# A change to a kernel

A Trainium2 kernel in raw Bass. Each change is traced through the code before it is run; then its result is given, and at the end why.

## The inputs

From the reference program:

~~~python
D_MODEL = 1024
BATCH = 1
SEQ = 256
DEPTH = 2
GRID_W = 64
HEAD_DIM = 128
ATTN_WIDTH = D_MODEL
N_HEADS = ATTN_WIDTH // HEAD_DIM
N_KV_HEADS = 2
GROUP = N_HEADS // N_KV_HEADS
KV_WIDTH = N_KV_HEADS * HEAD_DIM
Q_BLOCK = 128
ROPE_THETA = 10000.0
ROPE_HALF = HEAD_DIM // 2
POOL_WINDOWS = (2, 4, 8, 16)
N_POOL_GROUPS = 4
POOL_WIDTH = D_MODEL // 2
POOL_GROUP_DIM = POOL_WIDTH // N_POOL_GROUPS
IN_COLS = ATTN_WIDTH + 2 * KV_WIDTH + POOL_WIDTH + 2 * D_MODEL
N_PEER_HEADS = 8
PEER_QUERY_DIM = 512
SUBKEY_DIM = PEER_QUERY_DIM // 2
N_KEYS = 128
N_EXPERTS = N_KEYS * N_KEYS
PEER_TOPK = 16
TOKEN_BLOCK = 128
N_ADA = 6
EPS = 1e-6
DEPTH_2 = 4
N_MIXERS = 3
HEAD_DIM_2 = 64
ROT_DIM = HEAD_DIM_2 // 4
ROPE_THETA_2 = 500000.0
NORM_EPS = 1e-6
D_FF = 4 * D_MODEL
DIFF_HEADS = D_MODEL // (2 * HEAD_DIM_2)
DIFF_QK_WIDTH = DIFF_HEADS * 2 * HEAD_DIM_2
DIFF_V_DIM = 2 * HEAD_DIM_2
DIFF_IN = 2 * DIFF_QK_WIDTH + DIFF_HEADS * DIFF_V_DIM
DENSE_Q_BLOCK = 128
MOBA_TOPK = 3
def setup_inputs(seed=0):
    out = dict(first_inputs(seed))
    for name, value in second_inputs(seed + 1).items():
        if name != "x":
            out[name + "_2"] = value
    return out
def setup_inputs(seed=0):
    import zlib
    import numpy as np
    out = dict(_drawn_inputs(seed))
    spreads = {}
    factors = {'q_norm_w': 8.0,
     'k_norm_w': 8.0,
     'pool_scale': 2.972,
     'mlp_norm_g_2': 3.204,
     'diff_lam_q2_2': 4.059,
     'diff_subln_g_2': 3.852,
     'swa_b_in_2': 25.668,
     'swa_sinks_2': 18.377,
     'final_norm_g_2': 7.86}
    for name, (base, spread) in spreads.items():
        noise = np.random.default_rng([zlib.crc32(name.encode()), seed]).standard_normal(out[name].shape)
        drawn = base * np.exp(spread * noise) if base else spread * noise
        out[name] = __import__('jax').numpy.asarray(drawn.astype(out[name].dtype))
    for name, factor in factors.items():
        out[name] = (out[name] * factor).astype(out[name].dtype)
    return out
~~~

## The kernel

This version passes the check below. Parts that the changes do not touch are left out, as marked.

~~~python
from contextlib import ExitStack
import concourse.bass as bass
import numpy as np
from concourse import mybir
F32 = mybir.dt.float32
F32R = mybir.dt.float32r
I32 = mybir.dt.int32
U32 = mybir.dt.uint32
ALU = mybir.AluOpType
ACT = mybir.ActivationFunctionType
AX = mybir.AxisListType.X
P = 128
D = 1024
S = 256
NT = S // P
KC = D // P
UC = 512
RING = 4
RING2 = 2
NPC = 4
DEPTH = 2
EPS = 1e-6
N_ADA = 6
HD1 = 128
NQ1, NKV1 = 8, 2
NPG = 4
PH = 8
NKEY = 128
NEXP = NKEY * NKEY
TOPK = 16
GB = 8
NSET = 4
SETROWS = TOPK // NSET
VLAG = 2
LANDED = 16 * PH * NT * TOPK // GB
VLANDED = 16 * SETROWS * PH * NT
DEPTH2 = 4
HD2 = 64
ROT = 16
D_FF = 4096
SWA_IN = 1280
IN_UNITS = [(n * UC, UC) for n in range(6)]
SWA_UNITS = [(D, 256), (0, UC), (UC, 256), (UC + 256, 256)]
POOL_WINDOWS = (2, 4, 8, 16)
CONSTS = [("ident", 128), ("cos", 128), ("sin", 128), ("zero", 512), ("causal", 512),
          ("band", 512), ("pool", 2048), ("inv", 8), ("iota", 16),
          ("m32", 128), ("g16", 16), ("m8", 128)]
COFF = {}
CW = 0
for _n, _w in CONSTS:
    COFF[_n] = (CW, CW + _w)
    CW += _w
CRES = COFF["m8"][0]
def const_table():
    t = np.zeros((P, CW), np.float32)
    def put(name, a):
        lo, hi = COFF[name]
        t[:, lo:hi] = a.reshape(P, hi - lo)
    put("ident", np.eye(P, dtype=np.float32))
    tok = np.arange(S)
    inv1 = (1.0 / (np.float32(10000.0) ** (np.arange(0, 64, 2, dtype=np.float32) / np.float32(64)))).astype(np.float32)
    ang = np.stack([(tok // 64).astype(np.float32)[:, None] * inv1,
                    (tok % 64).astype(np.float32)[:, None] * inv1], 1)
    for name, f in (("cos", np.cos), ("sin", np.sin)):
        a = f(ang.astype(np.float64)).astype(np.float32).reshape(NT, P, 64)
# ... lines 66 to 160 left out
def program(nc, T, out):
    with ExitStack() as ctx:
# ... lines 163 to 183 left out
        vbuf = sb("vbuf", [P, GB, D])
# ... lines 185 to 202 left out
        vals = sb("vals", [P, 2, TOPK])
        idxu = sb("idxu", [P, 2, TOPK], U32)
        idxf = sb("idxf", [P, 2, TOPK])
        posu = sb("posu", [P, 3, TOPK], U32)
        posfl = sb("posfl", [P, 4, TOPK])
        base_f = sb("base_f", [P, 1])
        tops = sb("tops", [P, 4, TOPK])
        nmx = sb("nmx", [P, 4, 1])
        smax = sb("score_max", [P, 2, NT])
        eidx = sb("eidx", [P, 4, TOPK], U32)
        hdot = sb("hdot", [P, 4, TOPK])
        gel = sb("gel", [P, 4, TOPK])
        eg = sb("eg", [P, 4, TOPK])
        ers = sb("ers", [P, 4, 2])
        actw = sb("actw", [P, 4, TOPK])
# ... lines 218 to 232 left out
        wst = rowb[:, 0, :].rearrange("p (b g c) -> p b g c", b=2, g=TOPK)
# ... lines 234 to 238 left out
        eidxT = small[:, 3 * P:3 * P + 4 * TOPK].bitcast(U32).rearrange("p (b n) -> p b n", b=4)
# ... lines 240 to 264 left out
        def idx_at(cb):
            return psS[:, 0, 32 * (cb % 2):32 * (cb % 2) + TOPK]
# ... lines 267 to 305 left out
        s_wide = sem("wide_params_loaded")
# ... lines 307 to 309 left out
        mix_ld = [sem(f"next_mix_slot_loaded{i}") for i in range(2)]
        s_par = sem("params_loaded")
        s_poolw = sem("pool_weights_loaded")
        ld = [sem(f"ring_slot_loaded{i}") for i in range(RING)]
        x_ready = sem("x_ready")
        n_sq = sem("norm_squares")
        n_rec = sem("norm_reciprocal")
        n_rstd = sem("norm_rstd")
# ... lines 318 to 348 left out
        sk_ld = [sem(f"sub_keys_loaded{i}") for i in range(2)]
# ... lines 350 to 356 left out
        u_ld = [sem(f"u_rows_landed{i}") for i in range(GB)]
        v_ld = [sem(f"v_set_landed{i}") for i in range(NSET)]
# ... lines 359 to 373 left out
        xr_ready = sem("token_rows_in_psum")
        h_ready = sem("expert_dots_ready")
        gate_ready = sem("router_exp_ready")
        gelu_ready = sem("gelu_ready")
        rl_done = sem("relu_done")
        a_done = sem("mlp_act_ready")
        hi_ready = sem("piece_high_ready")
        lo_ready = sem("piece_low_ready")
        pc_used = sem("piece_used")
        xh_ready = sem("xT_high_ready")
        xf_ready = sem("first_xT_ready")
        xl_ready = sem("first_xT_low_ready")
        lo3_ready = sem("last_piece_low_ready")
        hd_sq = sem("head_squares_summed")
        gate_read = sem("first_gate_rows_read")
        sq_done = sem("relu_squared")
        ahi_done = sem("act_high_ready")
        lam_e = sem("lambda_exponents")
        lam_x = sem("lambda_exps")
        rope_arg = sem("rope_args_ready")
        rope_cs = sem("rope_tables_ready")
        dchain = sem("dve_step")
        achain = sem("act_step")
        pchain = sem("pool_step")
        s_out = sem("output_stored")
        arrive = sem("layer_arrived")
        go = sem("layer_go")
        waits_met = sem("waits_met")
        cleared = [ld, sk_ld, mix_ld, [s_par, s_wide, s_poolw, x_ready, n_sq, n_rec, n_rstd,
                   xn_ready, tr_done, tr_used, lin_done, lin_used, p_tr, p_col, s_ada,
                   acc_ready, qk_ready, hn_sq, hn_rs, sc_done, sc_used, sm_max,
                   ex_done, pn_done, pt_copied, pt_done, pv_done, pv_used, pl_mm, pl_cp, tok_ready,
                   merged_ready, x0_ready, rec0_ready, rstd0_ready, ps0_done, ps0_used, sk_done, sk_used, q_done, q_used, ps_done, ps_used,
                   idx_ready, u_free, v_free, h_ready, xr_ready, gate_ready, gelu_ready,
                   s_m8, ri_ready, it_done, it_used, rw_ready, wt_done, wst_ready,
                   rl_done, a_done, hi_ready, lo_ready, pc_used, xh_ready, xf_ready, xl_ready, lo3_ready, hd_sq, gate_read,
                   achain]]
        def wait_loop(eng, s, value, alone=False):
            eng.wait_ge(s, value)
            if alone and not isinstance(value, int):
                eng.sem_inc(waits_met, 1)
        def layer_end(eng, l):
            eng.sem_inc(arrive, 1)
            wait_loop(eng, go, l + 1)
        block = ctx.enter_context(nc.Block())
        @block.sync
        def _(sp):
            def unit(u, src, *free):
                slot, _ = UNIT_AT[u]
                if free:
                    sp.wait_ge(*free)
                    if free[0] is lo_ready:
                        sp.wait_ge(lo3_ready, free[1] // 3)
                sp.dma_start((raw_unit(slot) if u[0] == "in" or u in FIRST_ADA else ring[:, slot, :, :].rearrange("p k n -> p (k n)"))
                             .rearrange("p (k n) -> p k n", k=KC), src).then_inc(ld[slot], 16)
            def cols_of(w, lo, n):
                return w.rearrange("(k p) n -> p k n", p=P)[:, :, lo:lo + n]
# ... lines 431 to 443 left out
            for l in range(DEPTH):
                sp.dma_start(prow[0:48, :], T["ada_b"][l].rearrange("(r j) -> r j", j=P)).then_inc(s_par, 16)
                sp.dma_start(prow[48:56, :], T["norm_mix_w"][l].rearrange("(r j) -> r j", j=P)).then_inc(s_par, 16)
                sp.dma_start(prow[56:64, :], T["norm_ffn_w"][l].rearrange("(r j) -> r j", j=P)).then_inc(s_par, 16)
                sp.dma_start(prow[64:72, :], T["c"].rearrange("a (r j) -> (a r) j", j=P)).then_inc(s_par, 16)
                sp.dma_start(prow[72:76, :], T["pool_scale"][l].rearrange("(r j) -> r j", j=P)).then_inc(s_par, 16)
# ... lines 450 to 460 left out
                sp.dma_start(wrow[:, 0, :], T["q_norm_w"][l].rearrange("(a d) -> a d", a=1).to_broadcast([P, HD1])).then_inc(s_wide, 16)
                sp.dma_start(wrow[:, 1, :], T["k_norm_w"][l].rearrange("(a d) -> a d", a=1).to_broadcast([P, HD1])).then_inc(s_wide, 16)
                sp.dma_start(mixw[:, :, :], T["pool_mix_w"][l].rearrange("g c d -> c g d")).then_inc(s_wide, 16)
# ... lines 464 to 467 left out
                for g in range(2):
                    lo = (3 * g + 2) * D
                    sp.dma_start(rowb[:, g, :], T["ada_b"][l][lo:lo + D].rearrange("(a d) -> a d", a=1).to_broadcast([P, D])).then_inc(s_wide, 16)
# ... lines 471 to 483 left out
                sp.dma_start(poolw, T["w_pool_o"][l].rearrange("(k p) n -> p k n", p=P)).then_inc(s_poolw, 16)
                unit(("w", 0), cols_of(T["w_out"][l], 0, UC), lin_done, 8)
                unit(("w", 1), cols_of(T["w_out"][l], UC, UC))
                def query_load(h, j, first):
# ... lines 488 to 491 left out
                    sp.dma_start(ring[:, j, :, :], cols_of(T["w_query"][l], h * UC, UC)
                                 if isinstance(h, int) else
                                 T["w_query"][l].rearrange("(k p) (h n) -> h p k n", p=P, n=UC)[h]).then_inc(ld[j], 16)
                def keys_load(h, j, first):
                    if not first:
                        wait_loop(sp, sk_done, h - 1)
                    sp.dma_start((pr if first else skn)[:, j, :, :], T["sub_keys"][l].rearrange("h q n d -> h n q d")[h]).then_inc(sk_ld[j], 16)
                def mix_load(n, *free):
                    sp.wait_ge(*free)
                    for t in range(2):
                        sp.dma_start(mix_at[n % 2][t], cols_of(T["ada_w"][1 - l], n * UC, UC)[:, 4 * t:4 * t + 4, :]).then_inc(mix_ld[n % 2], 16)
# ... lines 503 to 515 left out
                with sp.Fori(1, PH // 2) as hp:
                    for j in range(2):
                        query_load(2 * hp + j, j, False)
                        keys_load(2 * hp + j, j, False)
                sp.wait_ge(v_free, NSET * 2 * PH)
                sp.dma_start(ring[:, 0, :, :], cols_of(T["w_in"][l + 1] if l + 1 < DEPTH else T["diff_w_in_2"][0], 0, UC)).then_inc(in0_ld, 16)
                if l + 1 == DEPTH:
                    sp.wait_ge(xr_ready, 2 * PH)
                    sp.dma_start(expert_gain, T["final_norm_w"].rearrange("(a d) -> a d", a=1).to_broadcast([P, D])).then_inc(s_fin, 16)
                wait_loop(sp, arrive, 4 * l + 4, alone=True)
                for group in cleared:
# ... lines 527 to 531 left out
            for i, m in enumerate(MIXERS2):
# ... lines 533 to 541 left out
                def unit2(src, kc=KC, cols=UC):
# ... lines 543 to 546 left out
                    sp.dma_start(dst.rearrange("p (k n) -> p k n", k=kc), src).then_inc(ld[slot], 16)
# ... lines 548 to 563 left out
                with sp.Fori(0, 3) as r:
                    for k, src in enumerate((down[2 * r], up[2 * r + 2], down[2 * r + 1], up[2 * r + 3])):
# ... lines 566 to 568 left out
                        sp.dma_start(dst.rearrange("p (k n) -> p k n", k=KC if k % 2 else 4), src).then_inc(ld[at], 16)
# ... lines 570 to 577 left out
        def _(pe):
# ... lines 579 to 737 left out
            with pe.Fori(0, DEPTH) as l:
                C = Counts()
                pe.wait_ge(s_par, 80)
# ... lines 741 to 750 left out
                for n in range(8):
# ... lines 752 to 762 left out
                    if n == 5:
                        pe.wait_ge(pl_cp, 1)
                        pe.wait_ge(s_wide, 80)
# ... lines 766 to 796 left out
                for n in range(2):
                    slot, landed = UNIT_AT["o", n]
                    pe.wait_ge(ld[slot], landed)
# ... lines 800 to 825 left out
                def out_columns(u):
                    slot, landed = UNIT_AT["w", u]
                    pe.wait_ge(ld[slot], landed)
# ... lines 829 to 852 left out
                pe.wait_ge(s_poolw, 16)
# ... lines 854 to 866 left out
                def query_keys(h, j):
                    wait_loop(pe, sk_ld[j], 16 if isinstance(h, int) and h < 2 else (h - j) * 8 + 16)
                    if not (isinstance(h, int) and h == 0):
                        wait_loop(pe, ps_used, h)
                        wait_loop(pe, q_used, 2 * h)
                        wait_loop(pe, sk_used, h)
                    for q in range(2):
                        for c in range(2):
                            mm = pe.transpose(psS[:, 1, (2 * q + c) * NKEY:(2 * q + c + 1) * NKEY],
                                              (pr if isinstance(h, int) and h < 2 else skn)[:, j, q, c * P:(c + 1) * P], ident)
                    mm.then_inc(sk_done, 1)
                    wait_loop(pe, ld[j], (h - j) * 8 + 16 * (QBASE[j] + 1))
# ... lines 879 to 890 left out
                    wait_loop(pe, q_used, 2 * h + 2)
                    for t in range(NT):
                        for q in range(2):
                            for c in range(2):
                                mm = pe.matmul(psS[:, 1, (2 * t + q) * NKEY:(2 * t + q + 1) * NKEY],
                                               qTx[:, 2 * q + c, t * P:(t + 1) * P], skT[:, 2 * q + c, :],
                                               start=(c == 0), stop=(c == 1))
                    mm.then_inc(ps_done, 1)
                def indices_by_pair(c, cb):
                    wait_loop(pe, ri_ready, c + 1)
                    if isinstance(c, int) and c == 1:
                        pe.wait_ge(it_used, 1)
                    pe.matmul(idx_at(cb), rep_i[:, cb % 2, :], cst("g16"), start=True, stop=True,
                              skip_group_check=True).then_inc(it_done, 1)
                def weights_by_pair(h, j, t, ahead=True):
                    cb = NT * j + t
                    c = (h - j) * 2 + cb
                    wait_loop(pe, rw_ready, c + 1)
                    if ahead or cb < 3:
                        wait_loop(pe, it_used, c + 2)
                    pe.matmul(w_at(cb), rep_w, cst("g16"), start=True, stop=True, skip_group_check=True).then_inc(wt_done, 1)
                def expert_sum(h, j, t, ahead=True, asked=False, last=False):
                    cb = NT * j + t
                    c = (h - j) * 2 + cb
                    wait_loop(pe, wst_ready, c + 1)
# ... lines 916 to 922 stand in the diff
                                               vrow(SETROWS * s + b)[:, half * 512:(half + 1) * 512], start=False, stop=last and s == NSET - 1,
                                               skip_group_check=True)
                        if not last or t == 0:
                            mm.then_inc(v_free, 1)
                        elif s == NSET - 1:
                            mm.then_inc(last_sum, 1)
                        if asked and s < 2:
                            query_rows(h + 2, j, 2 * s)
                            query_rows(h + 2, j, 2 * s + 1)
                            if s == 1:
                                key_scores(h + 2)
                normed_rows(0, lambda g: psT[:, g, :])
                query_keys(0, 0)
                pe.wait_ge(sk_used, 1)
                pe.wait_ge(tr_used, tr1 + 4)
                first_query(0)
                tr2 = C.tr
                merged_rows(1)
                first_scores(0)
                pe.wait_ge(lin_used, lin0 + 5)
                rows_back(0)
                pe.wait_ge(lin_used, lin0 + 6)
                half_linear(2, 1, xT, KC, out_columns(0), copied_from(tr2))
                half_linear(3, 1, xT, KC, out_columns(1))
                pe.wait_ge(lin_done, lin0 + 8)
                pe.sem_inc(v_free, NSET - 1)
                indices_by_pair(0, 0)
                pe.wait_ge(tr_used, C.tr)
                normed_rows(1, lambda g: lin[:, g, :])
                C.norm += 1
                pe.wait_ge(ps0_used, 1)
                pe.wait_ge(tr_used, C.tr)
                first_query(1)
                rows_back(1)
                first_scores(1)
                query_keys(1, 1)
                pe.wait_ge(sk_done, 2)
                pe.sem_inc(v_free, 1)
                for part in range(4):
                    query_rows(1, 1, part)
                key_scores(1)
                pe.wait_ge(tr_used, C.tr)
                pe.wait_ge(lin_used, C.lin)
# ... lines 966 to 978 stand in the diff
                        expert_sum(PH - 2 + j, j, t, ahead=(j == 0), last=(j == 1))
                layer_end(pe, l)
            C = Counts(RING2)
            C.slot[0] = -1
            pe.wait_ge(s_rows, 96)
            pe.transpose(psT[:, 0, 0:80], rows2[0:80, :], ident[0:80, 0:80]).then_inc(p_tr, 1)
            pe.wait_ge(p_col, 1)
            def row_groups(C, first, used=None):
                if used is None:
                    pe.wait_ge(x_ready, 1)
                else:
                    pe.wait_ge(lin_used, used)
                for k in range(2 * first, 2 * first + 4, 2):
                    tr_group(C, [x[:, t, (k + b) * P:(k + b + 1) * P] for b in range(2) for t in range(NT)])
            def linear2(cols, tr0=None, between=None):
                for p in range(NPC):
                    if tr0 is not None:
                        pe.wait_ge(tr_used, tr0 + p + 1)
                    linear_piece(cols, p)
                    if between is not None:
                        between(p)
            def linear_piece(cols, p):
                pair = 2 * (C.lin % 2)
                if p == 0 and C.lin >= 2:
                    pe.wait_ge(lin_used, C.lin - 1)
# ... lines 1004 to 1015 left out
            for i, m in enumerate(MIXERS2):
# ... lines 1017 to 1136 left out
                with pe.Fori(0, 3) as r:
# ... lines 1138 to 1146 left out
        def _(act):
# ... lines 1148 to 1152 left out
            def norm(C, layer=None):
                if C.x:
                    act.wait_ge(x_ready, C.x)
# ... lines 1156 to 1158 left out
                for t in range(NT):
                    if t:
                        act.wait_ge(n_sq, 2 * n + 1)
                    elif n:
                        act.wait_ge(n_rstd, n)
                    if layer is not None:
                        wait_loop(act, x_done, 2 * layer + (t + 1), alone=True)
                    act.activation(tokb[:, 0, :], x[:, t, :], ACT.Square, accum_out=st[:, t:t + 1]).then_inc(n_sq, 1)
                act.wait_ge(n_rec, n + 1)
                act.activation(st[:, 4:6], st[:, 2:4], ACT.Sqrt).then_inc(n_rstd, 1)
# ... lines 1169 to 1209 left out
            with act.Fori(0, DEPTH) as l:
# ... lines 1211 to 1213 left out
                def first_high(n, p):
# ... lines 1215 to 1217 left out
                    elif p == 0:
                        act.wait_ge(ld[slot], landed)
# ... lines 1220 to 1260 left out
                def norm_row(t, ready, rec, rstd):
                    act.wait_ge(*ready)
                    act.activation(tokb[:, t, :], x[:, t, :], ACT.Square, accum_out=st[:, t:t + 1]).then_inc(n_sq, 1)
# ... lines 1264 to 1270 left out
                def query_copies(h):
                    wait_loop(act, sk_done, h + 1)
                    act.activation(skT.rearrange("p a k -> p (a k)"), psS[:, 1, :], ACT.Copy).then_inc(sk_used, 1)
                    for half in range(2):
                        wait_loop(act, q_done, 2 * h + half + 1)
                        lo = 2 - 2 * half
                        act.activation(qTx[:, lo:lo + 2, :].rearrange("p a s -> p (a s)"), psS[:, 1, :], ACT.Copy).then_inc(q_used, 1)
                def token_rows(t):
                    act.activation(x_row, tokb[:, t, :], ACT.Copy).then_inc(xr_ready, 1)
                def gate_exp(h, j, t):
                    cb = NT * j + t
                    wait_loop(act, idx_ready, (h - j) * 2 + cb + 1)
                    act.activation(eg[:, cb, :], tops[:, cb, :], ACT.Exp, bias=nmx[:, cb, :],
                                   accum_out=ers[:, cb, 0:1]).then_inc(gate_ready, 1)
                def hidden_gelu(h, j, t):
                    cb = NT * j + t
                    wait_loop(act, h_ready, ((h - j) * 2 + cb) * 16 + 16)
                    act.activation(gel[:, cb, :], hdot[:, cb, :], ACT.Gelu).then_inc(gelu_ready, 1)
                act.wait_ge(sk_done, 1)
                act.activation(skT.rearrange("p a k -> p (a k)"), psS[:, 1, :], ACT.Copy).then_inc(sk_used, 1)
                act.wait_ge(merged_ready, 4)
                first_query_copy(0)
                act.wait_ge(tr_used, 4 + 5 + 4 + 8)
                token_rows(0)
                norm_row(1, (x_ready, 1), (n_rec, 2), n_rstd)
                C.norm += 1
                C.xn += 2
                C.x += 1
# ... lines 1299 to 1313 stand in the diff
                    gate_exp(PH - 2 + j, j, 1)
                    hidden_gelu(PH - 2 + j, j, 1)
                    if j == 0:
                        token_rows(0)
                        gate_exp(PH - 1, 1, 0)
                wait_loop(act, rope_arg, l + 1)
                act.activation(cs2[:, :, :, :].rearrange("p a t f -> p (a t f)"), ang[:, 4:6, :, :].rearrange("p a t f -> p (a t f)"), ACT.Sin).then_inc(rope_cs, 1)
                layer_end(act, l)
            C = Counts(RING2)
            C.slot[0] = -1
            norm(C, DEPTH)
            C.x = 1
            def row_squares(C):
                act.wait_ge(x_ready, C.x)
                n = C.norm
                for t in range(NT):
                    if t:
                        act.wait_ge(n_sq, 2 * n + 1)
                    act.activation(tokb[:, 0, :], x[:, t, :], ACT.Square, accum_out=st[:, t:t + 1]).then_inc(n_sq, 1)
                C.norm += 1
            def row_rstd(C, i):
                act.wait_ge(n_rec, C.norm)
                act.activation(st[:, 4:6], st[:, 2:4], ACT.Sqrt).then_inc(n_rstd, 1)
                act.wait_ge(n_rstd, i + 2)
            def high_at(slot, landed, q0, kind, w, first=False, pieces=range(NPC)):
                if pieces[0] == 0:
                    wait_loop(act, *((in0_ld, 16 * DEPTH + 16) if isinstance(landed, int) and landed == 0 else (ld[slot], landed)))
# ... lines 1341 to 1367 left out
            for i, m in enumerate(MIXERS2):
# ... lines 1369 to 1434 left out
                with act.Fori(0, 3) as r:
# ... lines 1436 to 1454 left out
            act.wait_ge(x_ready, C.x)
# ... lines 1456 to 1458 left out
        def _(dve):
# ... lines 1460 to 1467 left out
            def restart_chain():
                dve.sem_clear(dchain)
                chain[0] = 0
            def norm(C, gain_row=None):
                n = C.norm
                dve.wait_ge(n_sq, 2 * n + 2)
                link(dve.tensor_scalar(st[:, 2:4], st[:, 0:2], 1.0 / D, EPS, ALU.mult, ALU.add))
                link(dve.reciprocal(st[:, 2:4], st[:, 2:4]))
                dve.sem_inc(n_rec, 1)
                dve.wait_ge(n_rstd, n + 1)
# ... lines 1478 to 1486 left out
            def row_stats(C):
                dve.wait_ge(n_sq, 2 * C.norm + 2)
                link(dve.tensor_scalar(st[:, 2:4], st[:, 0:2], 1.0 / D, EPS, ALU.mult, ALU.add))
                link(dve.reciprocal(st[:, 2:4], st[:, 2:4]))
                dve.sem_inc(n_rec, 1)
# ... lines 1492 to 1509 left out
            def residual_unit(C, gates, n):
# ... lines 1511 to 1519 left out
                if n == 1:
                    dve.wait_ge(lin_used, C.lin)
                    dve.sem_inc(x_ready, 1)
# ... lines 1523 to 1532 left out
            def residual_half(C, n, ready, row_scale=None):
# ... lines 1534 to 1544 left out
                if n == 1:
                    dve.wait_ge(lin_used, C.lin)
                    dve.sem_inc(x_ready, 1)
# ... lines 1548 to 1673 left out
            def ada_unit(n, half=None):
# ... lines 1675 to 1677 left out
                if half != 1:
                    dve.wait_ge(ld[slot], landed)
# ... lines 1680 to 1682 left out
            def next_mix_unit(n, half=None):
                q = SUM_AT["mix", n]
                if half != 1:
                    dve.wait_ge(mix_ld[n % 2], 32 * (n // 2 + 1))
# ... lines 1687 to 1713 left out
            with dve.Fori(0, DEPTH) as l:
                C = Counts()
                restart_chain()
# ... lines 1717 to 1747 left out
                dve.wait_ge(s_wide, 80)
# ... lines 1749 to 1815 left out
                def residual_row(t, u):
# ... lines 1817 to 1821 left out
                    if u == 1:
                        dve.wait_ge(lin_used, C.lin)
                        dve.sem_inc(x_ready if t else x0_ready, 1)
                def norm_row(t):
                    dve.wait_ge(n_sq, 2 + t + 1)
                    link(dve.tensor_scalar(st[:, 2 + t:3 + t], st[:, t:t + 1], 1.0 / D, EPS, ALU.mult, ALU.add))
                    link(dve.reciprocal(st[:, 2 + t:3 + t], st[:, 2 + t:3 + t]))
                    dve.sem_inc(n_rec if t else rec0_ready, 1)
                    dve.wait_ge(*((n_rstd, 2) if t else (rstd0_ready, 1)))
# ... lines 1831 to 1859 left out
                merge(0, 1)
                gate_row(1, 0, psS[:, 1, :])
                ada_unit(11, 0)
                row_columns(0, psT_bank)
                merge(1, 0)
                ada_unit(11, 1)
                next_mix_unit(3, 0)
                residual_row(0, 0)
                next_mix_unit(3, 1)
                gate_row(1, 1, psS[:, 1, :])
                residual_row(0, 1)
                norm_row(0)
                scaled_columns(0, psT_bank)
                merge(1, 1)
                row_columns(1, psT_bank)
                dve.wait_ge(s_ada, len(SUMS))
                link(dve.tensor_copy(mix_sums[:, :], psS[:, 0, 256:256 + 4 * NMIX]))
                dve.sem_inc(u_free, GB)
                def top16(src, work, n, v, iu):
                    link(dve.max(v[:, 0:8], src))
                    link(dve.max_index(iu[:, 0:8], v[:, 0:8], src))
                    link(dve.match_replace(work, v[:, 0:8], src, -3e38))
                    link(dve.max(v[:, 8:16], work))
                    link(dve.max_index(iu[:, 8:16], v[:, 8:16], work))
                def topk(h, j, t):
                    for part in range(4):
# ... lines 1886 to 1892 stand in the diff
                        dve.sem_inc(ps_used if t else ps0_used, 1)
                    elif t == 0 and part == 0:
                        wait_loop(dve, ps_done, h + 1)
                        link(dve.tensor_copy(topb[:, :, 0, :], psS[:, 1, :].rearrange("p (a n) -> p a n", n=NKEY)))
                        dve.sem_inc(ps_used, 1)
                    if part < 2:
                        q = part
                        top16(topb[:, 2 * t + q, 0, :], topb[:, 2 * t + q, 1, :], NKEY, vals[:, q, :], idxu[:, q, :])
                        return
                    grid = [P, TOPK, TOPK]
                    def down(a):
                        return a.rearrange("p (a b) -> p a b", b=1).to_broadcast(grid)
                    def along(a):
                        return a.rearrange("p (a b) -> p a b", a=1).to_broadcast(grid)
                    def m(q):
                        return sc2[:, q, :].rearrange("p (a b) -> p a b", a=TOPK)
                    if part == 2:
                        link(dve.tensor_copy(idxf[:, :, :], idxu[:, :, :]))
                        link(dve.tensor_tensor(m(0), down(vals[:, 0, :]), along(vals[:, 1, :]), ALU.add))
                        if not (isinstance(h, int) and h < 2):
                            wait_loop(dve, v_free, h * 8 + (4 * t - 8), alone=True)
                        top16(sc2[:, 0, :], sc2[:, 1, :], 256, tops[:, cb, :], posu[:, 0, :])
                        link(dve.tensor_scalar(nmx[:, cb, :], tops[:, cb, 0:1], -1.0, None, ALU.mult))
                        return
                    link(dve.tensor_scalar(posu[:, 1, :], posu[:, 0, :], 4, None, ALU.logical_shift_right))
                    link(dve.tensor_scalar(posu[:, 2, :], posu[:, 0, :], 15, None, ALU.bitwise_and))
                    link(dve.tensor_copy(posfl[:, 0:2, :], posu[:, 1:3, :]))
                    for q in range(2):
                        link(dve.tensor_tensor(m(2 + q), down(posfl[:, q, :]), along(cst("iota")), ALU.is_equal))
                        link(dve.tensor_tensor(m(4 + q), m(2 + q), along(idxf[:, q, :]), ALU.mult))
                        link(dve.tensor_reduce(posfl[:, 2 + q, :], m(4 + q), AX, ALU.add))
                    link(dve.scalar_tensor_tensor(out=posfl[:, 0, :], in0=posfl[:, 2, :], scalar=float(NKEY), in1=posfl[:, 3, :],
                                                  op0=ALU.mult, op1=ALU.add))
                    link(dve.tensor_scalar(posfl[:, 1, :], posfl[:, 0, :], base_f[:, 0:1], None, ALU.add))
                    link(dve.tensor_copy(eidx[:, cb, :], posfl[:, 1, :]))
                    dve.sem_inc(idx_ready, 1)
                    if not (isinstance(h, int) and h == 0):
                        wait_loop(dve, it_done, h * 2 + (t - 1))
                    dve.tensor_tensor(rep_i[:, cb % 2, :].rearrange("p (a k) -> p a k", k=TOPK),
                                      along8(posfl[:, 1, :]), m8[:, :].rearrange("p (a k) -> p a k", k=TOPK),
                                      ALU.mult).then_inc(ri_ready, 1)
                def along8(a):
                    return a.rearrange("p (a k) -> p a k", a=1).to_broadcast([P, 8, TOPK])
                def take_indices(c, cb):
                    wait_loop(dve, it_done, c + 1)
                    dve.tensor_copy(eidxT[:, cb % 4, :], idx_at(cb)).then_inc(it_used, 1)
                def dots(h, j, t, ahead=True, ranked=True, plan=None, rows_after=None):
                    if plan is None:
                        plan = [[(h + 1, 1 - j, t, part)] if ranked else [] for part in range(4)]
                    cb = NT * j + t
                    c = (h - j) * 2 + cb
# ... lines 1944 to 1950 stand in the diff
                            if rows_after == k:
# ... lines 1952 to 1958 stand in the diff
                    link(dve.scalar_tensor_tensor(out=actw[:, cb, :], in0=eg[:, cb, :], scalar=ers[:, cb, 1:2], in1=gel[:, cb, :],
                                                  op0=ALU.mult, op1=ALU.mult))
                    dve.tensor_tensor(rep_w.rearrange("p (a k) -> p a k", k=TOPK), along8(actw[:, cb, :]),
                                      m8[:, :].rearrange("p (a k) -> p a k", k=TOPK), ALU.mult).then_inc(rw_ready, 1)
                    if ahead:
                        take_indices(c + 1, cb + 1)
                    for part in plan[3]:
                        topk_part(*part)
                def stationaries(h, j, t):
                    cb = NT * j + t
                    c = (h - j) * 2 + cb
                    if not (isinstance(h, int) and h == 0):
                        wait_loop(dve, v_free, h * 8 + 4 * t)
                    wait_loop(dve, wt_done, c + 1)
                    grid = [P, 4, 4, 32]
                    dve.tensor_tensor(wst[:, cb % 2, :, :].rearrange("p (b s) n -> p b s n", b=4),
                                      cst("m32").rearrange("p (a s n) -> p a s n", a=1, s=4).to_broadcast(grid),
                                      w_at(cb).rearrange("p (b s n) -> p b s n", b=4, s=4).to_broadcast(grid),
                                      ALU.mult).then_inc(wst_ready, 1)
                dve.wait_ge(s_m8, 16)
                topk(0, 0, 0)
                rows_back(0)
                residual_row(1, 0)
                take_indices(0, 0)
                residual_row(1, 1)
                norm_row(1)
                C.norm += 1
                C.xn += 2
                C.x += 1
                scaled_columns(1, lin_bank)
                dots(0, 0, 0, plan=[[], [(0, 0, 1, step) for step in range(4)], [], []], rows_after=7)
                stationaries(0, 0, 0)
                dots(0, 0, 1, plan=[[(1, 1, 0, 0), (1, 1, 0, 1)], [(1, 1, 0, 2), (1, 1, 0, 3)],
                                    [(1, 1, 1, 0), (1, 1, 1, 1)], [(1, 1, 1, 2), (1, 1, 1, 3)]])
                stationaries(0, 0, 1)
# ... lines 1994 to 2004 stand in the diff
                for t in range(NT):
                    dots(PH - 1, 1, t, ahead=(t == 0), ranked=False)
                    stationaries(PH - 1, 1, t)
                restart_chain()
                link(dve.tensor_scalar(base_f[:, :], base_f[:, :], float(NEXP), None, ALU.add))
                dve.wait_ge(s_rows, 96)
                link(dve.tensor_copy(posf[:, :], posi[:, :]))
                for t in range(NT):
                    ins = dve.tensor_scalar(ang[:, 0, t, :], cst("inv"), posf[:, t:t + 1], None, ALU.mult)
                link(ins)
                TWO_PI = 2.0 * np.pi
                c1 = 6.28125
                c2 = float(np.array(np.array([TWO_PI - c1], np.float32).view(np.uint32) & np.uint32(0xFFFFF000)).view(np.float32)[0])
                c3 = float(np.float32(TWO_PI - c1 - c2))
                ROUND = 12582912.0
                for q, quarter in ((0, 0.25), (1, 0.0)):
                    a, k, r = ang[:, 0, :, :], ang[:, 1, :, :], ang[:, 4 + q, :, :]
                    link(dve.tensor_scalar(k, a, 1.0 / TWO_PI, quarter, ALU.mult, ALU.add))
                    link(dve.tensor_scalar(k, k, ROUND, None, ALU.add))
                    link(dve.tensor_scalar(k, k, -ROUND, None, ALU.add))
                    link(dve.scalar_tensor_tensor(out=r, in0=k, scalar=-c1, in1=a, op0=ALU.mult, op1=ALU.add))
                    link(dve.scalar_tensor_tensor(out=r, in0=k, scalar=-c2, in1=r, op0=ALU.mult, op1=ALU.add))
                    link(dve.scalar_tensor_tensor(out=r, in0=k, scalar=-c3, in1=r, op0=ALU.mult, op1=ALU.add))
                    if quarter:
                        link(dve.tensor_scalar(r, r, float(np.pi / 2), None, ALU.add))
                    link(dve.tensor_scalar(r, r, 3.1415925, -3.1415925, ALU.min, ALU.max))
                dve.sem_inc(rope_arg, 1)
                for t in range(NT):
                    if t == 0:
                        dve.wait_ge(v_free, NSET * 2 * PH)
# ... lines 2035 to 2059 left out
            restart_chain()
# ... lines 2061 to 2064 left out
            dve.sem_inc(x_ready, 1)
# ... lines 2066 to 2069 left out
            for i, m in enumerate(MIXERS2):
# ... lines 2071 to 2088 left out
                if m is SWA:
                    dve.wait_ge(s_late, 32)
                    dve.wait_ge(n_rstd, i + 2)
# ... lines 2092 to 2206 left out
                with dve.Fori(0, 3) as r:
# ... lines 2208 to 2226 left out
            dve.wait_ge(n_rstd, DEPTH2 + 2)
# ... lines 2228 to 2232 left out
        def _(pool):
            table = {"u": T["expert_u"].rearrange("l e d -> (l e) d"), "v": T["expert_v"].rearrange("l e d -> (l e) d")}
            with pool.Fori(0, DEPTH) as l:
# ... lines 2236 to 2240 left out
                def u_rows(c, g):
# ... lines 2242 to 2244 left out
                    if n >= GB:
                        pool.wait_ge(h_ready, n - GB + 4)
                    else:
                        pool.wait_ge(u_free, n + 4)
                    for k in range(4 * g, 4 * g + 4):
                        pool.indirect_dma_start(
                            out=ubuf[:, (16 * c + k) % GB, :], out_offset=None, in_=table["u"],
                            in_offset=bass.IndirectOffsetOnAxis(ap=eidx[:, c % 4, k:k + 1], axis=0),
                        ).then_inc(u_ld[(16 * c + k) % GB], 16)
                def v_rows(q):
# ... lines 2255 to 2258 left out
                    for b in range(SETROWS):
                        g = 4 * b + s
                        pool.indirect_dma_start(
                            out=vrow(SETROWS * s + b), out_offset=None, in_=table["v"],
                            in_offset=bass.IndirectOffsetOnAxis(ap=eidxT[:, c % 4, g:g + 1], axis=0),
                        ).then_inc(v_ld[s], 16)
                for c in range(NT * PH):
# ... lines 2266 to 2269 left out
                for q in range(NSET * NT * PH - VLAG, NSET * NT * PH):
# ... lines 2271 to 2300 left out
~~~

## The check

Each version is built for the chip and then run in the instruction-level simulator with its race detector on. The run must end, and the outputs must be finite and agree with the reference within bounds. A version can fail by a data race, a semaphore race, a deadlock, NaN or inf, wrong values, a read of memory that it has not written, or a refusal by the build. The simulator fills memory that was never written with NaN and refuses most reads of bytes that still belong to an earlier tile.

## Change 1, to the kernel above

~~~diff
--- before.py
+++ after.py
@@ -916,7 +916,7 @@
                     for s in range(NSET):
                         if s == 2 and ahead:
                             indices_by_pair(c + 2, cb + 2)
-                        wait_loop(pe, v_ld[s], l * VLANDED + (h - j) * 128 + 64 * (cb + 1))
+                        wait_loop(pe, v_ld[s], l * VLANDED + 64 * (c + 1))
                         for half in range(2):
                             for b in range(4):
                                 mm = pe.matmul(lin[32 * b:32 * b + 32, 2 * half + t, :], wst[:, cb % 2, 4 * b + s, :],
@@ -966,13 +966,12 @@
                 for b in range(4):
                     mm = pe.matmul(lin[:, b, :], ident, cst("zero"), start=True, stop=False, skip_group_check=True)
                 indices_by_pair(1, 1)
-                with pe.Fori(0, PH // 2 - 1) as hp:
-                    for j in range(2):
-                        weights_by_pair(2 * hp + j, j, 0)
-                        query_keys(2 * hp + 2 + j, j)
-                        expert_sum(2 * hp + j, j, 0, asked=True)
-                        weights_by_pair(2 * hp + j, j, 1)
-                        expert_sum(2 * hp + j, j, 1)
+                for h in range(PH - 2):
+                    weights_by_pair(h, h % 2, 0)
+                    query_keys(h + 2, h % 2)
+                    expert_sum(h, h % 2, 0, asked=True)
+                    weights_by_pair(h, h % 2, 1)
+                    expert_sum(h, h % 2, 1)
                 for j in range(2):
                     for t in range(NT):
                         weights_by_pair(PH - 2 + j, j, t, ahead=(j == 0))
@@ -1299,15 +1298,15 @@
                 first_query_copy(1)
                 query_copies(1)
                 gate_exp(0, 0, 0)
-                with act.Fori(0, PH // 2 - 1) as hp:
-                    for j in range(2):
-                        hidden_gelu(2 * hp + j, j, 0)
-                        token_rows(1)
-                        gate_exp(2 * hp + j, j, 1)
-                        query_copies(2 * hp + 2 + j)
-                        hidden_gelu(2 * hp + j, j, 1)
-                        token_rows(0)
-                        gate_exp(2 * hp + j + 1, 1 - j, 0)
+                for h in range(PH - 2):
+                    j = h % 2
+                    hidden_gelu(h, j, 0)
+                    token_rows(1)
+                    gate_exp(h, j, 1)
+                    query_copies(h + 2)
+                    hidden_gelu(h, j, 1)
+                    token_rows(0)
+                    gate_exp(h + 1, 1 - j, 0)
                 for j in range(2):
                     hidden_gelu(PH - 2 + j, j, 0)
                     token_rows(1)
@@ -1886,7 +1885,6 @@
                         topk_part(h, j, t, part)
                 def topk_part(h, j, t, part):
                     cb = NT * j + t
-                    restart_chain()
                     if isinstance(h, int) and h == 0 and part == 0:
                         dve.wait_ge(ps_done if t else ps0_done, 1)
                         link(dve.tensor_copy(topb[:, 2 * t:2 * t + 2, 0, :], psS[:, 1, 2 * t * NKEY:(2 * t + 2) * NKEY].rearrange("p (a n) -> p a n", n=NKEY)))
@@ -1944,7 +1942,7 @@
                     wait_loop(dve, xr_ready, c + 1)
                     for k in range(TOPK):
                         n = 16 * cb + k
-                        wait_loop(dve, u_ld[n % GB], l * LANDED + (h - j) * 64 + 16 * (n // GB + 1))
+                        wait_loop(dve, u_ld[n % GB], l * LANDED + (32 * c + 16 * (k // GB + 1)))
                         dve.tensor_tensor_reduce(ubuf[:, n % GB, :], ubuf[:, n % GB, :], x_row, 1.0, 0.0,
                                                  ALU.mult, ALU.add, hdot[:, cb, k:k + 1]).then_inc(h_ready, 1)
                         if k in (3, 7, 11):
@@ -1952,7 +1950,7 @@
                                 rows_back(1)
                             for part in plan[k // 4]:
                                 topk_part(*part)
-                    wait_loop(dve, gate_ready, c + 1, alone=True)
+                    dve.wait_ge(gate_ready, c + 1)
                     restart_chain()
                     link(dve.reciprocal(ers[:, cb, 1:2], ers[:, cb, 0:1]))
                     wait_loop(dve, gelu_ready, c + 1)
@@ -1994,11 +1992,10 @@
                 for t in range(NT):
                     dots(1, 1, t)
                     stationaries(1, 1, t)
-                with dve.Fori(1, PH // 2 - 1) as hp:
-                    for j in range(2):
-                        for t in range(NT):
-                            dots(2 * hp + j, j, t)
-                            stationaries(2 * hp + j, j, t)
+                for h in range(2, PH - 2):
+                    for t in range(NT):
+                        dots(h, h % 2, t)
+                        stationaries(h, h % 2, t)
                 for t in range(NT):
                     dots(PH - 2, 0, t)
                     stationaries(PH - 2, 0, t)
~~~

### Trace

1. Hunks in order.
 - PE `expert_sum`: the wait on `v_ld[s]` becomes `l * VLANDED + 64 * (c + 1)`.
 - PE main loop: `pe.Fori(0, PH // 2 - 1)` over pairs becomes a Python loop `h` in 0..5. It touches `lin`, `psS`, `wst`, `rep_w`, `skn` and the semaphores `rw_ready`, `it_used`, `wst_ready`, `v_free`.
 - ACT main loop: the same unrolling. It touches `gel`, `eg`, `ers`, `x_row`, `skT`, `qTx`.
 - DVE `topk_part`: `restart_chain()` is removed (semaphore `dchain`).
 - DVE `dots`: the `u_ld` wait becomes `l * LANDED + (32 * c + 16 * (k // GB + 1))`.
 - DVE `dots`: the `gate_ready` wait loses `alone=True`.
 - DVE main loop: `Fori(1, 3)` becomes `h` in 2..5.

2. Does the `v_ld` value change? The old form is `(h - j) * 128 + 64 * (cb + 1)`, with `c = (h - j) * 2 + cb`, so `64 * c = (h - j) * 128 + 64 * cb`. For h=0, t=0 both give 64. For h=3, j=1, t=1: cb=3, c=7, old 256+256=512, new 64*8=512. For h=7, t=1: c=15, old 768+256=1024, new 1024. `VLANDED = 16*4*8*2 = 1024`, so the second layer continues from there. The values are equal.

3. PE loop coverage. Old: hp 0..2, j 0..1 gives h=0..5. New: `range(6)` with `h % 2` gives the same h, j and order. `query_keys(h + 2, h % 2)` gets 2..7. What changes is that `h` is an int, so every `isinstance` branch needs a check.
 - `query_keys`: at h=2 the test `h < 2` is false, so the wait is `(2 - 0) * 8 + 16 = 32` on `sk_ld[0]`, the second load. At h=7, j=1 it is 64, the fourth load into `sk_ld[1]`. The source is `skn`, as before. `h == 0` does not occur here.
 - `indices_by_pair(c + 2, cb + 2)`: the special case is `c == 1`, and the argument runs from 2 to 13, so it is not taken. The bank columns use `cb % 2`, unchanged.
 - `weights_by_pair`: with `ahead` true it waits `it_used >= c + 2`. For h=0, t=0 that is 2, and `take_indices(1, 1)` in `dots(0,0,0)` supplies it after `take_indices(0, 0)`. The PE has issued `indices_by_pair(1, 1)` before the loop, so that `it_done` arrives.
 - `key_scores(h + 2)`: its printed wait is `q_used >= 2 * h + 2` with no type test. The bodies around `query_rows` (lines 879 to 890) are left out, so a type test there cannot be read.

4. Handover to the tail on the PE: after h=5 the tail takes h=6, 7 with j=0, 1. It was already written with ints. At h=5, t=1 the loop issues `indices_by_pair(13, 5)`; the tail at h=6, t=0 issues index 14 and at t=1 index 15. No index is missed or repeated.

5. ACT loop. At h=0: gelu of c=0, token rows, `gate_exp(0,0,1)` for c=1, `query_copies(2)`, gelu c=1, token rows, `gate_exp(1, 1, 0)`: cb=2, c=(1-1)*2+2=2. At h=5, j=1: `gate_exp(6, 0, 0)`, c=12, cb=0. The old last trip gave `2*2+1+1 = 6` with `1 - j = 0`, identical. None of `query_copies`, `gate_exp`, `hidden_gelu` tests the type of `h`. `j` is rebound by the tail's own loop. Nothing moves relative to the other engines.

6. DVE loop. Old hp 1, 2 gives h=2..5; new `range(2, 6)` gives the same. `dots` ranks `(h + 1, 1 - j, t, part)`, so `topk_part` sees int h=3..6. The first branch needs `h == 0`, not taken. The second, `t == 0 and part == 0`, waits `ps_done >= h + 1`: for h=3, 4. In part 2, `h < 2` is false, so `v_free >= h * 8 + 4 * t - 8`: h=3, t=0 gives 16; h=6, t=1 gives 44. These are the numbers the register form computed. `it_done >= h * 2 + t - 1` and, in `stationaries`, `v_free >= h * 8 + 4 * t` are also unchanged.

7. The `u_ld` value. Old: `n // GB = 2 * cb + k // 8`, total `(h - j) * 64 + 32 * cb + 16 * (k // 8 + 1)`, which is `32 * c + 16 * (k // 8 + 1)`. At h=3, t=0, k=9: cb=2, c=6, old 128+16*6=224, new 192+32=224. At c=15, k=15: 480+32=512=`LANDED`. The slot `n % GB` is untouched. Equal.

8. Does the removed `restart_chain()` leave a stale count? `restart_chain` clears `dchain` and sets `chain[0] = 0`. Inside the old hardware loop the Python count had to match at each trip's start, which the restart assured. The DVE middle loop is now unrolled, so no back-edge crosses a growing count between the layer's start and the restart after the last `dots`. The layer's own `Fori` still begins with `restart_chain()`. The body of `link` is left out, but both the semaphore and the Python count carry on together when neither is reset.

9. Is the remaining clear, in `dots`, still ordered? It follows `dve.wait_ge(gate_ready, c + 1)` on the same engine. Before it stand the `topk_part` links; previously the last `topk_part` also left a nonzero count there, so the same clear followed the same kind of link. After it, `reciprocal` and the `actw` link give 2, and part 3 of `topk_part` continues from 2 through about 12 more. The next `dots` adds parts 0 to 2 and clears again. A full `topk` is about 31 links, so between the clears in `dots` counts stay in tens; the layer's head, up to the clear in the first `dots`, runs longer. Waits up to 1024 already exist on `u_ld`, so the size is not a new kind of value.

10. Does the vector engine lose an ordering the clear gave? The Trainium skill's VectorE page says that pipeline DRAIN does not make a same-engine read-after-write safe and that a semaphore removes the stale read. A semaphore clear supplies no such completion wait, and the links that do are kept. In `top16`, every step is still linked. No protection is lost.

11. `alone` on `gate_ready`: `wait_loop` adds `sem_inc(waits_met, 1)` only when the value is not an int. Every call now has int `h`, so `c + 1` is an int and plain `wait_ge` is the same. The `v_free` wait in part 2 likewise no longer increments `waits_met`; no printed line waits on it. Int dots such as `dots(1, 1, t)` already took this form.

12. Register-valued waits remain only through `l`: `l * LANDED + const` and `l * VLANDED + const`. The int calls before and after the old loops used that form. There are now more distinct constants, and register pressure cannot be counted from the printed lines. No buffer grows and no operand changes.

13. Weighing: waits, slots, counts and order match on all three engines, and the outer SP loop still loads h=2..7. The riskiest place is the removed clear in `topk_part`, closed by the loop `for h in range(2, PH - 2)`, which leaves no back-edge over the chain, and by the restart at the head of each layer. The unseen `query_rows` and register use are the residual doubt. The forecast is a pass.

Verdict before the run: it passes the check (chance of passing: 88 in 100).

### Result

The version passed the check. It also gave the right result on a Trainium2 chip.

## Why change 1 passed

A near version deadlocked:

~~~text
DeadlockException: Deadlock detected!
simulate(): machine quiescent with 29 timeline(s) still parked — deadlock:
  core 0 I-11116: parked on SemWait { wait: SyncWait { sync_type: semaphore, id: 162, ant_name: Some("u_rows_landed1"), wait_mode: sem_ge_imm, wait_value: Some(64), wait_reg: None }, receive_overhead_ns: 7 }
  core 0 I-14853: parked on Pool's wait for descriptor-ring space: semaphore 169 is at 64 and must reach 1088, the software DGE's count for a DMA issued earlier. If it was cleared without a dma_reset, or decremented other than by inc_swdge_sem(mode="sub"), Pool hangs here on hardware too.
[cut]
~~~

From that version to this one:

~~~diff
--- before.py
+++ after.py
@@ -33,4 +33,6 @@
 SETROWS = TOPK // NSET
 VLAG = 2
+LANDED = 16 * PH * NT * TOPK // GB
+VLANDED = 16 * SETROWS * PH * NT
 DEPTH2 = 4
 HD2 = 64
@@ -398,5 +400,5 @@
         go = sem("layer_go")
         waits_met = sem("waits_met")
-        cleared = [ld, sk_ld, mix_ld, u_ld, v_ld, [s_par, s_wide, s_poolw, x_ready, n_sq, n_rec, n_rstd,
+        cleared = [ld, sk_ld, mix_ld, [s_par, s_wide, s_poolw, x_ready, n_sq, n_rec, n_rstd,
                    xn_ready, tr_done, tr_used, lin_done, lin_used, p_tr, p_col, s_ada,
                    acc_ready, qk_ready, hn_sq, hn_rs, sc_done, sc_used, sm_max,
@@ -915,5 +917,5 @@
                         if s == 2 and ahead:
                             indices_by_pair(c + 2, cb + 2)
-                        pe.wait_ge(v_ld[s], 64 * (c + 1))
+                        wait_loop(pe, v_ld[s], l * VLANDED + 64 * (c + 1))
                         for half in range(2):
                             for b in range(4):
@@ -1941,5 +1943,5 @@
                     for k in range(TOPK):
                         n = 16 * cb + k
-                        dve.wait_ge(u_ld[n % GB], 32 * c + 16 * (k // GB + 1))
+                        wait_loop(dve, u_ld[n % GB], l * LANDED + (32 * c + 16 * (k // GB + 1)))
                         dve.tensor_tensor_reduce(ubuf[:, n % GB, :], ubuf[:, n % GB, :], x_row, 1.0, 0.0,
                                                  ALU.mult, ALU.add, hdot[:, cb, k:k + 1]).then_inc(h_ready, 1)
~~~

The easiest place to break is the pair of waits on Pool's gathers. `u_ld` and `v_ld` are raised by `pool.indirect_dma_start(...)`. The message states the deciding rule: Pool waits for descriptor-ring space on the software DGE's count for an earlier DMA, and clearing that semaphore without a `dma_reset` leaves the count unreachable.

The near version listed `u_ld, v_ld` in `cleared` and waited for layer-local values. Its Pool was parked with semaphore 169 at 64, needing 1088. Here `VLANDED` is 16*4*8*2 = 1024, so 1088 is 1024 + 64: the first layer's total was still counted by the DGE but wiped from the semaphore. 1088 exceeds the 2 * 512 = 1024 that a `u_ld` slot gets over both layers, so 169 is likely a `v_ld`. The DVE wait on `u_rows_landed1` for 64 fits `32 * c + 16 * (k // GB + 1)` at c=1, k=9, likely starved behind Pool.

The passing version leaves both groups out of `cleared`, and its waits carry `l * VLANDED` and `l * LANDED`. The change rewrites only the second term, to equal values: h=3, t=0, k=9 gives 224 both ways. The unrolled loops keep the same order of h, and each DVE `dots` still clears `dchain` through its own `restart_chain()`.

The trace in hindsight. The forecast was right. Steps 2 and 7 decided it: the rewritten waits equal the old ones and keep the layer offset; recounted, 1024 and 224 hold. They did not ask why the counts must run on across layers, the rule the near run shows.

Step 12 is false: "Register-valued waits remain only through `l`". SP still runs `sp.Fori(1, PH // 2) as hp`, whose `keys_load` reaches `wait_loop(sp, sk_done, h - 1)` with a register `h`.

Step 3 left `query_rows` open and step 8 `link`, both on left-out lines; step 9's remark on the layer's head also rests there. The pass settles the doubts over `query_rows` and register use for this version.

To carry over. When waits on semaphores raised by Pool's indirect DMAs are rewritten in a loop over layers, check that those semaphores are not cleared between layers without a `dma_reset`, and that, where they are not cleared, every wait keeps the earlier layers' total.
